# A change to a kernel

A Trainium2 kernel in raw Bass. Each change is traced through the code before it is run; then its result is given, and at the end why.

## The inputs

From the reference program:

~~~python
D_MODEL = 2048
BATCH = 1
SEQ = 512
DEPTH = 1
DEC_BATCH = 1
DEC_SEQ = 64
PAST_LEN = 256
CHUNK = 64
N_META = 16
EPS = 1e-6
MLSTM_H = 8
MLSTM_DH = 128
MLSTM_W = MLSTM_H * MLSTM_DH
HGRN_H = 4
HGRN_DK = 128
HGRN_DV = 128
HGRN_W = HGRN_H * HGRN_DV
RWKV_H = 8
RWKV_DH = 64
RWKV_W = RWKV_H * RWKV_DH
RWKV_RANK_W = 64
RWKV_RANK_A = 64
RWKV_GN_EPS = 64e-5
N_BRANCH = 3
A_SIZES = (MLSTM_W, MLSTM_W, MLSTM_W, MLSTM_H, MLSTM_H, MLSTM_W, MLSTM_W)
B_SIZES = (HGRN_H * HGRN_DK, HGRN_H * HGRN_DK, HGRN_W, HGRN_W)
C_SIZES = (RWKV_W, RWKV_W, RWKV_W, RWKV_RANK_W, RWKV_RANK_A, RWKV_W)
G_SIZES = (D_MODEL,) * N_BRANCH
A_COLS = sum(A_SIZES)
B_COLS = sum(B_SIZES)
C_COLS = sum(C_SIZES)
G_COLS = sum(G_SIZES)
N_IN = A_COLS + B_COLS + C_COLS + G_COLS
kernel_name = 'hybrid_mlstm_hgrn2_rwkv7_stream_step'
~~~

The reference program's inputs, by name, type and shape:

~~~text
x_prompt: float32 [1, 512, 2048]
x_sample: float32 [1, 64, 2048]
state_mlstm_C: float32 [1, 1, 8, 128, 128]
state_mlstm_n: float32 [1, 1, 8, 128]
state_mlstm_m: float32 [1, 1, 8]
state_hgrn_S: float32 [1, 1, 4, 128, 128]
state_rwkv_S: float32 [1, 1, 8, 64, 64]
cache_rwkv_shift: float32 [1, 1, 1, 2176]
meta_tokens: float32 [16, 2048]
norm_pre: float32 [1, 2048]
norm_post: float32 [1, 2048]
w_in: float32 [1, 2048, 15504]
mlstm_b_i: float32 [1, 8]
mlstm_b_f: float32 [1, 8]
mlstm_norm: float32 [1, 1024]
hgrn_lb_logits: float32 [1, 512]
hgrn_norm: float32 [1, 512]
rwkv_mu: float32 [1, 2176]
rwkv_w0: float32 [1, 512]
rwkv_w_up: float32 [1, 64, 512]
rwkv_a0: float32 [1, 512]
rwkv_a_up: float32 [1, 64, 512]
rwkv_k_k: float32 [1, 512]
rwkv_k_a: float32 [1, 512]
rwkv_r_k: float32 [1, 512]
rwkv_gn_g: float32 [1, 512]
rwkv_gn_b: float32 [1, 512]
w_proj_a: float32 [1, 1024, 2048]
w_proj_b: float32 [1, 512, 2048]
w_proj_c: float32 [1, 512, 2048]
w_out: float32 [1, 2048, 2048]
~~~

## The kernel

This version passes the check below. Parts that the changes do not touch are left out, as marked.

~~~python
from contextlib import ExitStack
import numpy as np
import concourse.bass as bass
from concourse import mybir
F32 = mybir.dt.float32
F32R = mybir.dt.float32r
ALU = mybir.AluOpType
ACT = mybir.ActivationFunctionType
AX = mybir.AxisListType
P = 128
D = 2048
KT = D // P
NS, NM, NP = 64, 16, 512
T = NS + NM + NP
# ... lines 15 to 150 left out
    def __add__(self, c):
        n = self.n
        return n.i * (n.per // 2 * self.k) + ((n.base + n.j) // 2 * self.k + c)
class Steps:
    def __init__(self, sem, names):
        self.sem, self.names, self.next = sem, names.split(), 0
        assert len(set(self.names)) == len(self.names)
    def after(self, i, step):
        return self.sem, i * len(self.names) + (self.names.index(step) + 1)
    def done(self, instruction, step):
        assert self.names[self.next % len(self.names)] == step, step
        self.next += 1
        return instruction.then_inc(self.sem, 1)
STEPS = {
    "setup_vector": """
        ones rows_clear i f f_size log_f b g m_max m m_ends ends low_mixed_step low_mixed low_1 low_2
        low_tanh scalar_args head_vectors""",
    "setup_scalar": """
        f_exp f_log m_rows low_exp low_last rows ends scalars""",
    "setup_tensor": """
        rows_turned ends_everywhere""",
    "setup_pool": """
        zeros cleared mlstm_cleared""",
    "mlstm_vector": """
        scalars n0 v_rows v_weighted decay_args probs state1 state2 state3 state4 states inside
        num den_size stats den den_inv aggr den_inv2 h_var h_scale h_unit n_out y""",
    "mlstm_scalar": """
        k_rows decays state_out""",
    "mlstm_tensor": """
        k_turned v_turned scores updates inside carried h_turned states_turned""",
    "mlstm_pool": """
        masked h_mean h_rstd""",
# ... lines 183 to 191 stand in the diff
        y_squares y_squares_hi y_log y_rstd state_out""",
    "rwkv_tensor": """
        ranks kk_lengths kk_turned bE_turned kE_turned bu_ uk_ yb_ yk_ turned0 au1 du1 v_turned turned1 au2 du2 turned2 au3
        du3 bonus_sums turned3 au4 du4 turned4 au5 du5 uk_v turned5 au6 du6 solved u_carried0 y_part0 state_part0 u_carried1 state_part1 y_part1
# ... lines 196 to 202 stand in the diff
        scaled4 args5 scaled5 args6 masked3 masked4 scaled6 masked5 masked6 state1 state2 state3 state4
        states z1 z2 gate o_unit y""",
    "hgrn_scalar": """
        soft log_f decay_exp end_exp exp0 exp1 exp2 k_rows exp3 exp4 exp5 v_rows exp6 o_sum0 o_sum1
        o_sum2 o_sum3 o_sum4""",
    "hgrn_pool": """
        o_mean o_rstd""",
    "hgrn_tensor": """
        pairs7 pairs0 k_turned pairs1 pairs2 pairs3 pairs4 v_turned pairs5 pairs6 updates outputs
        o_turned""",
    "row_hi": """
        a11 a12 s2 a22 s1 s3 s4""",
    "row_lo": """
        a11 a12 s2 a22 s1 s3 s4""",
    "row_sums": """
        s1 s2 s3 s4""",
    "row_products": """
        p1 p2 p6 p4 p5 p7 p3""",
    "row_copies": """
        p1""",
    "row_adds": """
        c11 u2 u5 u3 c22 c21 c12""",
    "row_sigmoids": """
        z o""",
    "row_gates": """
        silu both y""",
    "corner_sums": """
        b22 b22_12 t3 t2_part b21 t2 t4""",
    "corner_hi": """
        t3 t2 t4""",
    "corner_early_lo": """
        t3 t2""",
# ... lines 235 to 271 left out
def build(nc, x_all, w_stream, full_in, masks_in, vecs_in, low_in, c0_in, hgrn_s0, rwkv_s0, norm_post,
          y_prompt, y_sample, c_p, n_p, m_p, hs_p, rs_p, sh_p, c_s, n_s, m_s, hs_s, rs_s, sh_s):
    ctx = ExitStack()
    with ctx:
# ... lines 276 to 335 left out
        def halves(bank, n=HALF):
# ... lines 337 to 424 left out
        cz, cvv, bon, rh = (cv(T) for _ in range(4))
# ... lines 426 to 448 left out
        UU = cv(640, 10, 64)
# ... lines 450 to 457 left out
        ysb = UU[:, :, :].rearrange("p a b -> p (a b)")[:, 0:T]
# ... lines 459 to 467 left out
        yc, ysq, yv = cv(T), cv(T), cv(T)
        y_at = (x1_sums + 1280 + 1) // 2 * 2
        y_hi_r, y_lo_r = (tsum[:, a:a + T] for a in (y_at, y_at + T))
        bon_hi_r, bon_lo_r = tsum[:, 0:T], tsum[:, 2 * T:3 * T]
# ... lines 472 to 534 left out
        A_ = {k: steps(k) for k in ("mlstm_vector", "mlstm_scalar", "mlstm_tensor", "mlstm_pool")}
        C_ = {k: steps(k) for k in ("rwkv_vector", "rwkv_scalar", "rwkv_tensor", "rwkv_pool")}
        B_ = {k: steps(k) for k in ("hgrn_vector", "hgrn_scalar", "hgrn_tensor", "hgrn_pool")}
# ... lines 538 to 546 left out
        P_ = {k: steps(k) for k in ("merge_vector", "merge_scalar", "merge_tensor")}
# ... lines 548 to 781 left out
        def _(pe):
# ... lines 783 to 864 left out
            def turn_setup():
                pt, vt, at = S0["setup_tensor"], S0["setup_vector"], S0["setup_scalar"]
# ... lines 867 to 870 left out
            def setup_ends():
                pt, vt = S0["setup_tensor"], S0["setup_vector"]
                pe.wait_ge(*vt.after(0, "ends"))
                pt.done(mm(brb[:, 0:56], ones8[:, :], ME[0:8, :, :].rearrange("p a b -> p (a b)"), start=True, stop=True), "ends_everywhere")
            pt, vt, at, gt = (A_[k] for k in ("mlstm_tensor", "mlstm_vector", "mlstm_scalar", "mlstm_pool"))
            def turn_kv(N, i, last=None):
# ... lines 877 to 879 left out
                pe.wait_ge(*vt.after(i, "scalars"))
# ... lines 881 to 888 left out
            def scores(i, q_tile):
                pe.wait_ge(*at.after(i, "k_rows"))
                pe.wait_ge(*vt.after(i, "v_rows"))
# ... lines 892 to 896 left out
            def values(i):
                pe.wait_ge(*vt.after(i, "decay_args"))
                pe.wait_ge(*vt.after(i, "v_weighted"))
# ... lines 900 to 906 left out
                pe.wait_ge(*vt.after(i, "probs"))
# ... lines 908 to 911 left out
            def carried(i):
                pe.wait_ge(*vt.after(i, "states"))
# ... lines 914 to 917 left out
            def turn_h(i):
                pe.wait_ge(*vt.after(i, "h_unit"))
# ... lines 920 to 942 left out
            def turn_n():
                pe.wait_ge(*vt.after(NH_A - 1, "y"))
# ... lines 945 to 990 left out
                pe.wait_ge(*R_["copies"].after(p, "p1"))
                row_product(p, "p3", "s4", corner(KHI, THI))
            pe.wait_ge(*added(N_PAIRS - 1, "c21"))
            pt, vt, at, gt = (C_[k] for k in ("rwkv_tensor", "rwkv_vector", "rwkv_scalar", "rwkv_pool"))
            for i in range(NP_C):
                def N(j, i=i):
                    return C_N + C_RUN * i + j
                def ranks():
                    pe.wait_ge(ranks_in, 16 * i + 16)
                    if i:
                        pe.wait_ge(*at.after(i - 1, "state_out"))
                    else:
                        pe.wait_ge(states_out, 16 * (2 * NH_A + 2))
                    pe.wait_ge(*R_["adds"].after(N_PAIRS - 1, "c12"))
                    for h in range(2):
                        for m, bank in enumerate(br):
                            r = slice(64 * m, 64 * m + 64)
                            last = mm(bank[:, 512 * h:512 * h + HALF], low_w[r, :], low[r, HALF * h:HALF * h + HALF], start=True, stop=True)
                    pt.done(last, "ranks")
                def head_sums(bank, hi, lo, step=None):
                    for h in range(2):
                        tok = slice(HALF * h, HALF * h + HALF)
                        mm(bank[:, 512 * h:512 * h + HALF], blocks_r[:, :], hi[:, tok], start=True, stop=False)
                        last = mm(bank[:, 512 * h:512 * h + HALF], blocks_r[:, :], lo[:, tok], start=False, stop=True)
                    if step:
                        pt.done(last, step)
                def lengths():
                    pe.wait_ge(*at.after(i, "kk_squares"))
                    for h in range(2):
                        last = mm(bra[:, 512 * h:512 * h + HALF], blocks, ctmp[:, HALF * h:HALF * h + HALF], start=True, stop=True)
                    pt.done(last, "kk_lengths")
# ... lines 1022 to 1028 stand in the diff
                halves64 = [slice(0, 64), slice(64, 128)]
                late = [(h, c) for h in range(2) for c in range(1, NCH)]
                def span(c):
                    return slice(START[c], START[c] + P)
                def turn_to_rows(src, bank, step, ready):
                    pe.wait_ge(*vt.after(i, ready))
                    for c in range(NCH):
                        last = turn(bank[:, P * c:P * c + P], src[:, span(c)], ident)
                    pt.done(last, step)
                def pairs(lhs, rhs, step, free):
                    pe.wait_ge(*vt.after(i, "rh" if step == "yb_" else "kh"))
                    for f in free:
                        pe.wait_ge(*f)
                    for c in range(NCH):
                        for r, bank in zip(halves64, br):
                            last = mm(bank[:, P * c:P * c + P], lhs[r, span(c)], rhs[r, span(c)], start=True, stop=True)
                    pt.done(last, step)
                UNITS = [(2 * j + m, m) for j in range(5) for m in range(2)] + [(2 * j + m, 1 - m) for j in range(5) for m in range(2)]
                QUARTERS = [(2 * j + m, m ^ across) for j in range(5) for across in range(2) for m in range(2)]
                def place(q, m, crossed):
                    half, n = (q % 2, 5 * m + q // 2) if crossed else (m, q)
                    return halves64[half], n
                def a_d(lv, crossed):
                    for q, m in QUARTERS if crossed else UNITS:
                        r, (to, n) = halves64[m], place(q, m, crossed)
                        first = DD1[r, q, :].rearrange("p (b two w) -> p b two w", two=2, w=1 << lv)[:, :, 0, :]
                        last = mm(bra[to, JOIN_AT + 32 * n:JOIN_AT + 32 * n + 32], AT[r, q, r], first, start=True, stop=True)
                    pt.done(last, f"au{lv}")
                def d_a_d(lv, crossed):
                    for q, m in QUARTERS if crossed else UNITS:
                        r, (at_, n) = halves64[m], place(q, m, crossed)
                        d = DDP[at_, q // 2, r] if crossed else EE0[r, q, :]
# ... lines 1061 to 1063 left out
                def level_a_d(lv):
                    if lv == 1:
                        pe.wait_ge(*at.after(i, "t0"))
                    elif lv == LEVELS - 1:
                        pe.wait_ge(*vt.after(i, "w1"))
                        turn_squares(DD1, lv - 1)
                    else:
                        pe.wait_ge(*vt.after(i, "state0" if lv == 4 else f"inv{lv - 1}"))
# ... lines 1072 to 1081 left out
                def level_d_a_d(lv):
                    pe.wait_ge(*vt.after(i, f"low{lv}"))
# ... lines 1084 to 1099 left out
                def turn_first():
                    pe.wait_ge(*vt.after(i, "inv0"))
                    turn_squares(EE0, 0)
                def w1():
                    pe.wait_ge(*vt.after(i, "inv5"))
# ... lines 1105 to 1109 left out
                def solved():
                    pe.wait_ge(*vt.after(i, "inv6"))
# ... lines 1112 to 1118 left out
                def from_state(c):
                    pe.wait_ge(*vt.after(i, "tv" if c == 0 else f"state{c}"))
                    if c == 0:
                        pe.wait_ge(*at.after(i, "tk"))
                    n = LEN[c]
                    pt.done(mm(bra[0:n, 0:P], TKT[:, c, 0:n], DIAG[c % 2], start=True, stop=True), f"u_carried{c}")
                def to_state(c):
                    ut = utok.rearrange("p a b -> p (a b)")
                    heads = [slice(0, 64), slice(64, 128)]
                    def end_state():
                        L = LEN[c]
                        for key, o in ((c, 768), (5, 256)) if c == 0 else ((c, 768),):
                            for r in heads:
                                mm(bra[r, o:o + 64], bET[0:L, key, r], ut[0:L, r], start=True, stop=False)
                            for r in heads:
                                last = mm(bra[r, o:o + 64], kET[0:L, key, r], vT[0:L, c, r], start=False, stop=True)
                        pt.done(last, f"state_part{c}")
                    def output():
                        L, n = LEN[c], (NS if c == 0 else P)
                        for h, r in enumerate(heads):
                            mm(brb[r, 640 * h:640 * h + L], vT[0:L, c, r], KM[0:L, 5 * h + c, 0:L], start=True, stop=False)
                        for h, r in enumerate(heads):
                            mm(brb[r, 640 * h:640 * h + L], ut[0:L, r], BM[0:L, 5 * h + c, 0:L], start=False, stop=False)
                        for h, r in enumerate(heads):
                            last = mm(brb[r, 640 * h:640 * h + n], DIAG[c % 2][:, r], rh[:, START[c]:START[c] + n], start=False, stop=True)
                        pt.done(last, f"y_part{c}")
                    pe.wait_ge(*vt.after(i, f"u{c}"))
                    if c == 0:
                        output()
                        end_state()
                    else:
                        end_state()
# ... lines 1151 to 1160 stand in the diff
                    pt.done(turn(bra[:, 0:P], RST_END[:, :, :].rearrange("p a b -> p (a b)"), ident), "states_turned")
                product(N(0), {0: [lambda: pe.wait_ge(corner_hi, 1), lambda: pe.wait_ge(corner_lo, 1)], 15: [ranks]}, order=[*range(KH, KT), *range(KH)])
                product(N(1), {9: [lengths]})
                def turned_again(ready, src, bank, step, when):
                    pe.wait_ge(*at.after(i, ready))
                    turn_to_rows(src, bank, step, when)
                plan = [
                    (2, lambda: turn_to_rows(kkh, bra, "kk_turned", "kkh")),
                    (4, lambda: turn_to_rows(bE, brb, "bE_turned", "bE")),
                    (5, lambda: turned_again("kk_rows", kE, bra, "kE_turned", "kE")),
                ]
                free = (at.after(i, "bE_rows"), at.after(i, "kE_rows"))
                for block, name, lhs, rhs in ((7, "bu", bh, kkh), (10, "uk", kh, kkh), (13, "yb", bh, rh), (16, "yk", kh, rh)):
                    plan.append((block, lambda name=name, lhs=lhs, rhs=rhs, free=free: pairs(lhs, rhs, f"{name}_", free)))
                    free = (vt.after(i, name + "1"),)
                plan.append((19, turn_first))
                for lv, first, second in ((1, 22, 24), (2, 26, 27), (3, 29, 30), (4, 34, 35), (5, 37, 38), (6, 41, 44)):
                    plan.append((first, lambda lv=lv: level_a_d(lv)))
                    plan.append((second, lambda lv=lv: level_d_a_d(lv)))
                    if lv == 1:
                        plan.append((second, lambda: turn_to_rows(cvv, brb, "v_turned", "v")))
                plan += [(31, bonus), (39, w1), (46, solved)]
                block = 48
                for c in range(NCH):
                    plan += [(block, lambda c=c: from_state(c)), (block + 1, lambda c=c: to_state(c))]
                    block += 2
                plan += [(block + 2, means), (block + 5, turn_states), (block + 6, variances)]
                products([N(2), N(3), N(4), N(5)], plan, cols=[FULL_COLS, FULL_COLS, EVEN_COLS, EVEN_COLS])
            pt, vt, at = (B_[k] for k in ("hgrn_tensor", "hgrn_vector", "hgrn_scalar"))
            for i in range(NH_B):
                def N(j, i=i):
                    return B_N + B_RUN * i + j
# ... lines 1193 to 1203 left out
                def level_pairs(lv):
                    pe.wait_ge(*vt.after(i, f"scaled{lv}"))
# ... lines 1206 to 1213 left out
                def same_token():
                    pe.wait_ge(*vt.after(i, "k"))
# ... lines 1216 to 1218 left out
                def two_levels(lv):
                    if lv < 0:
                        same_token()
                    else:
                        pe.wait_ge(*vt.after(i, "masked0" if lv == 1 else f"scaled{lv + 1}"))
# ... lines 1224 to 1232 left out
                def outputs():
                    pe.wait_ge(*vt.after(i, "states"))
# ... lines 1235 to 1240 left out
                def turn_o():
                    pe.wait_ge(*vt.after(i, "o_unit"))
# ... lines 1243 to 1246 left out
                def turn_k():
                    pe.wait_ge(*vt.after(i, "khat"))
# ... lines 1249 to 1261 left out
            pt, vt, at = P_["merge_tensor"], P_["merge_vector"], P_["merge_scalar"]
            banks3 = [acc[0], acc[1], bra]
            RANGES = [range(0, 8), range(8, 12), range(12, 16)]
            def merge_pair(i):
                first = isinstance(i, int)
                for j in range(2):
# ... lines 1268 to 1270 left out
                    for b in range(3):
                        if j:
                            pe.wait_ge(*vt.after(i, f"part{b}_0"))
                        elif b == 2 and first:
                            pe.wait_ge(*B_["hgrn_vector"].after(NH_B - 1, "y"))
                        elif b == 2:
                            pe.wait_ge(*vt.after(i, "part0_0"))
# ... lines 1278 to 1294 left out
                pe.wait_ge(*vt.after(i, "part1_1"))
# ... lines 1296 to 1328 left out
        def _(act):
# ... lines 1330 to 1398 left out
            G, V, S, Q = (A_[k] for k in ("mlstm_tensor", "mlstm_vector", "mlstm_scalar", "mlstm_pool"))
# ... lines 1400 to 1526 left out
            G, V, S, Q = (C_[k] for k in ("rwkv_tensor", "rwkv_vector", "rwkv_scalar", "rwkv_pool"))
# ... lines 1528 to 1530 left out
            with looped(act, 0, NP_C) as i:
                def N(j):
                    return Num(C_N, C_RUN, i, j)
# ... lines 1534 to 1571 left out
                S.done(f(bon_hi_r, bon, ACT.Copy), "bonus_hi")
# ... lines 1573 to 1600 left out
                act.wait_ge(*Q.after(i, "square_zeros"))
# ... lines 1602 to 1604 left out
                for c in range(NCH):
                    act.wait_ge(*G.after(i, f"y_part{c}"))
                    for h in range(2):
                        r = slice(64 * h, 64 * h + 64)
                        last = f(ysb[r, START[c]:START[c] + LEN[c]], brb[r, 640 * h:640 * h + LEN[c]], ACT.Copy)
# ... lines 1610 to 1614 left out
                    elif c == NCH - 1:
                        act.wait_ge(*S.after(i, "out4"))
                        S.done(f(y_hi_r, ysb, ACT.Copy), "y_rows_hi")
                act.wait_ge(*V.after(i, "y_centred"))
                S.done(f(ysq, yc, ACT.Square), "y_squares")
                S.done(f(y_hi_r, yc, ACT.Square), "y_squares_hi")
# ... lines 1621 to 1629 left out
            G, V, S = (B_[k] for k in ("hgrn_tensor", "hgrn_vector", "hgrn_scalar"))
# ... lines 1631 to 1639 left out
                def N(j):
                    return B_N + B_RUN * i + j
# ... lines 1642 to 1704 left out
            G, V, S = P_["merge_tensor"], P_["merge_vector"], P_["merge_scalar"]
# ... lines 1706 to 1758 left out
        def _(dve):
            v = nc.vector
            def split_lo(m):
                s = SLOT_OF(m)
                dve.wait_ge(hi_done, m + 1)
                v.tensor_tensor(wlo[:, s, :], wraw[:, s, :], whi[:, s, :].bitcast(F32), ALU.subtract).then_inc(lo_done, 1)
# ... lines 1765 to 1797 left out
            split_lo(2)
# ... lines 1799 to 1827 left out
            split_lo(A_AT + 1)
# ... lines 1829 to 1848 left out
            G, V, S, Q = (A_[k] for k in ("mlstm_tensor", "mlstm_vector", "mlstm_scalar", "mlstm_pool"))
            dve.wait_ge(*S0["setup_pool"].after(0, "mlstm_cleared"))
            split_lo(A_AT + 2)
            def head(N, i, stores=None):
                def own(step):
                    dve.wait_ge(*V.after(i, step))
# ... lines 1855 to 1857 left out
                split_lo(N(3))
# ... lines 1859 to 1872 left out
                split_lo(N(4))
                dve.wait_ge(*G.after(i, "scores"))
                dve.wait_ge(*Q.after(i, "masked"))
# ... lines 1876 to 1891 left out
                split_lo(N(5))
# ... lines 1893 to 1919 left out
                dve.wait_ge(*Q.after(i, "h_rstd"))
# ... lines 1921 to 1947 left out
                def own(step):
                    dve.wait_ge(*S.after(c, step))
# ... lines 1950 to 2020 left out
            split_lo(G_AT + 3)
            corners(0)
            corners(1)
            split_lo(G_AT + 4)
            corners(2)
            split_lo(G_AT + 5)
# ... lines 2027 to 2042 left out
            for p in range(N_PAIRS):
# ... lines 2044 to 2064 left out
                if not top:
                    row_lo(p + 1, "a11")
                dve.wait_ge(*R_["adds"].after(p, "u2"))
                sum_row(p, "p5", u5_row, u2_row, "u5")
                if p and out_gates(p) is None and out_gates(p - 1) is not None:
                    gated(out_gates(p - 1))
                if top:
                    split_lo(C_N)
                else:
                    two_sums(p + 1)
                    third_sum(p + 1)
                sum_row(p, "p7", u3_row, u2_row, "u3")
                if not top:
                    row_lo(p + 1, "a12")
                dve.wait_ge(*R_["adds"].after(p, "u3"))
                dve.wait_ge(gates_out[1], 16 * (PLAIN // 2 + pairs_before(p, True)))
                if p >= 2:
                    dve.wait_ge(y_gated, 16 * pairs_before(p, False))
                sum_row(p, "p5", gbuf[1][:, TH:KEPT], u3_row, "c22")
                sum_row(p, "p4", gbuf[1][:, 0:TH], u3_row, "c21")
                if out_gates(p) is not None:
                    silu(out_gates(p))
                if top:
                    dve.wait_ge(corner_back[1], 16)
                    v.tensor_copy(xl[:, KLO, THI], saved[1]).then_inc(corner_lo, 1)
                sum_row(p, "p3", gbuf[0][:, TH:KEPT], u5_row, "c12")
            G, V, S, Q = (C_[k] for k in ("rwkv_tensor", "rwkv_vector", "rwkv_scalar", "rwkv_pool"))
            with looped(dve, 0, NP_C) as i:
                def N(j):
                    return Num(C_N, C_RUN, i, j)
                def own(step):
                    dve.wait_ge(*V.after(i, step))
# ... lines 2097 to 2103 stand in the diff
                v.tensor_scalar(pv[:, 16:18], pv[:, W0:A0 + 1], -1.0, None, ALU.mult)
                v.tensor_scalar(pv[:, KA1:KA1 + 1], pv[:, K_A:K_A + 1], -1.0, 1.0, ALU.mult, ALU.add)
                v.tensor_copy(PB[0][:, 0:1], pv[:, CACHE + 1:CACHE + 2])
# ... lines 2107 to 2112 stand in the diff
                own("ranks1")
                V.done(v.reciprocal(LL, LL), "decay")
                own("decay")
                V.done(v.tensor_scalar(cb, LL, -float(np.exp(-0.5)), None, ALU.mult), "log_decay")
                own("log_decay")
                V.done(v.tensor_tensor_scan(LL, mask("carry"), cb, 0.0, ALU.mult, ALU.add), "log_sums")
                own("log_sums")
                tt(kkh, LL, cb, ALU.subtract)
                tt(kE[:, 0:NS], LL[:, NS - 1:NS].to_broadcast([P, NS]), LL[:, 0:NS], ALU.subtract)
                tt(kE[:, NS:C0], LL[:, C0 - 1:C0].to_broadcast([P, NM]), LL[:, NS:C0], ALU.subtract)
                tt(kE[:, C0:T].rearrange("p (c n) -> p c n", c=4), LL[:, C0 + P - 1:T:P].unsqueeze(2).to_broadcast([P, 4, P]),
                   LL[:, C0:T].rearrange("p (c n) -> p c n", c=4), ALU.subtract, "log_decay_sums")
                own("streams_apart")
                dve.wait_ge(evac_done, N(0) + 1)
                dve.wait_ge(states_out, i * 64 + 16 * (2 * NH_A + 2))
                mixed(ck, PB[0], DD, pv[:, MU + 1:MU + 2], V, i, "k")
                own("k")
                V.done(v.tensor_scalar(kk, ck, pv[:, K_K:K_K + 1], None, ALU.mult), "kk_raw")
                V.done(v.reciprocal(ca, ca), "a")
                dve.wait_ge(*G.after(i, "kk_lengths"))
                V.done(v.tensor_scalar(split2(ctmp), halves(bra), 1e-24, None, ALU.max), "kk_floor")
                split_lo(N(2))
                own("a")
                V.done(v.tensor_scalar(cb, ca, pv[:, K_A:K_A + 1], pv[:, KA1:KA1 + 1], ALU.mult, ALU.add), "k_factor")
                own("k_factor")
                tt(ck, ck, cb, ALU.mult, "k_new")
                dve.wait_ge(*S.after(i, "kk_rsqrt"))
                v.tensor_copy(PB[0][:, 0:1], pv[:, CACHE + 2:CACHE + 3])
                tt(kk, kk, ctmp, ALU.mult, "kk")
                own("kk")
                dve.wait_ge(*S.after(i, "decay_exps"))
                tt(kkh, kkh, kk, ALU.mult, "kkh")
                tt(cb, kk, ca, ALU.mult, "b")
                own("b")
                tt(bE, kE, cb, ALU.mult, "bE")
                own("bE")
                tt(kE, kE, ck, ALU.mult, "kE")
                tt(bh, kh, cb, ALU.mult, "bh")
                own("bh")
                tt(kh, kh, ck, ALU.mult, "kh")
# ... lines 2153 to 2159 left out
                tt(rh, rh, cr, ALU.mult, "rh")
                V.done(v.scalar_tensor_tensor(out=bon, in0=cr, scalar=pv[:, R_K:R_K + 1], in1=ck, op0=ALU.mult, op1=ALU.mult), "bonus_terms")
                halves64 = [slice(0, 64), slice(64, 128)]
                def masked(dst, h, name, bank, after, step):
                    m = masks[:, CONST_AT[name][0]:CONST_AT[name][0] + 5 * P]
                    dve.wait_ge(*G.after(i, after))
                    tt(dst[:, 5 * h:5 * h + 5, :].rearrange("p a b -> p (a b)"), bank[:, 0:5 * P], m, ALU.mult, step)
                parts_of = bra[:, JOIN_AT:JOIN_AT + 320].rearrange("p (q n) -> p q n", q=10)
                def lower_parts(lv):
# ... lines 2169 to 2171 left out
                    if lv < LEVELS - 1:
                        last = tt(UU[:, :, 0:32], parts_of, masks[:, at:at + 32].unsqueeze(1).to_broadcast([P, 10, 32]), ALU.mult)
# ... lines 2174 to 2176 left out
                def subtract_parts(lv):
                    if lv < LEVELS - 1:
                        for m in range(2):
                            cols = DD1[:, m:10:2, :].rearrange("p q (b two w) -> p q b two w", two=2, w=1 << lv)[:, :, :, 0, :]
                            last = tt(cols, cols, parts_of[:, 5 * m:5 * m + 5, :].rearrange("p q (b w) -> p q b w", w=1 << lv), ALU.subtract)
                        if lv == LEVELS - 2:
                            V.done(last, "inv5_part")
                            own("inv5_part")
                            last = v.tensor_copy(DD1[64:128, 10, :], DD1[64:128, 0, :])
                    else:
                        for h in range(2):
                            last = v.tensor_scalar(DDT[0:64, 5 * h + 1:5 * h + 5, 64:128], bra[0:64, 256 * h:256 * h + 256].rearrange("p (q n) -> p q n", q=4),
                                                   -1.0, None, ALU.mult)
                    V.done(last, f"inv{lv}")
                own("bonus_terms")
                masked(AT, 0, "before", bra, "bu_", "bu0")
                masked(AT, 1, "before", brb, "bu_", "bu1")
                split_lo(N(3))
                masked(KTm, 0, "before", bra, "uk_", "uk0")
                masked(KTm, 1, "before", brb, "uk_", "uk1")
                masked(BM, 0, "causal", bra, "yb_", "yb0")
                masked(BM, 1, "causal", brb, "yb_", "yb1")
                up = CONST_AT["up"][0]
                own("bu1")
                for m, r in enumerate(halves64):
                    last = tt(UU[r, :, 0:32], AT[r, :, 64 * m + 1:64 * m + 64:2],
                              masks[r, up + 32 * m:up + 32 * m + 32].unsqueeze(1).to_broadcast([64, 10, 32]), ALU.mult)
                V.done(last, "low0")
                masked(KM, 0, "causal", bra, "yk_", "yk0")
                masked(KM, 1, "causal", brb, "yk_", "yk1")
                dve.wait_ge(*Q.after(i, "unit_blocks"))
                own("low0")
# ... lines 2209 to 2216 stand in the diff
                HALF_Z = T // 2
                for lv in range(1, LEVELS):
                    dve.wait_ge(*G.after(i, f"au{lv}"))
                    lower_parts(lv)
                    if lv == LEVELS - 1:
                        V.done(v.reciprocal(ybuf[:, HALF_Z:T], ybuf[:, HALF_Z:T]), "z2")
                    dve.wait_ge(*G.after(i, f"du{lv}"))
                    subtract_parts(lv)
                    if lv == 3:
                        dve.wait_ge(*G.after(i, "bonus_sums"))
                        V.done(v.tensor_tensor(split2(bon), halves(brb), split2(cvv), ALU.mult), "bonus")
                        dve.wait_ge(zero_states, 2)
                        v.tensor_copy(DIAG[0][0:64, 0:64], brb[0:64, 896:960])
                        V.done(v.tensor_copy(DIAG[0][64:128, 64:128], brb[64:128, 896:960]), "state0")
                    elif lv == 4:
                        dve.wait_ge(evac_done, N(3) + 1)
                        mixed(cz, PB[1], DD, pv[:, MU + 3:MU + 4], V, i, "z")
                    elif lv == 5:
                        dve.wait_ge(*G.after(i, "uk_v"))
                        own("z")
                        V.done(v.tensor_copy(W1[:, :, :].rearrange("p q n -> p (q n)"), bra[:, 0:640]), "w1")
                        dve.wait_ge(*S.after(i, "z_exp"))
                        V.done(v.tensor_scalar(ybuf[:, :], ybuf[:, :], 1.0, None, ALU.add), "z1")
                        own("z1")
                        V.done(v.reciprocal(ybuf[:, 0:HALF_Z], ybuf[:, 0:HALF_Z]), "z2_part")
                    elif lv == LEVELS - 1:
                        own("z2")
                        tt(cz, cz, ybuf[:, :], ALU.mult, "gate")
                        split_lo(N(5))
                dve.wait_ge(*G.after(i, "solved"))
                V.done(v.tensor_copy(TV[:, :, :].rearrange("p q n -> p (q n)"), bra[:, 0:640]), "tv")
                own("tv")
                ut = utok.rearrange("p a b -> p (a b)")
                for c in range(NCH):
                    n = NS if c == 0 else P
                    dve.wait_ge(*G.after(i, f"u_carried{c}"))
                    if c:
                        dve.wait_ge(*G.after(i, f"y_part{c - 1}"))
                    if c == 0:
                        v.tensor_scalar(ut[NS:C0, 0:P].rearrange("p (h n) -> p h n", h=2), TV[NS:C0, 0:6:5, :], -1.0, None, ALU.mult)
                    V.done(v.scalar_tensor_tensor(out=ut[0:n, 0:P].rearrange("p (h n) -> p h n", h=2), in0=bra[0:n, 0:P].rearrange("p (h n) -> p h n", h=2), scalar=-1.0,
                                                  in1=TV[0:n, c:c + 6:5, :], op0=ALU.mult, op1=ALU.subtract), f"u{c}")
                    dve.wait_ge(*G.after(i, f"state_part{c}"))
                    if c == 0:
                        for r in halves64:
                            last = v.tensor_copy(DIAG[1][r, r], bra[r, 256:320])
                        V.done(last, "state1")
                        for r in halves64:
                            last = v.scalar_tensor_tensor(out=RST_END[r, 1, :], in0=DIAG[0][r, r], scalar=eends[r, 0:1], in1=bra[r, 768:832],
                                                          op0=ALU.mult, op1=ALU.add)
                        V.done(last, "sample_state")
                    else:
                        own(f"state{c}")
                        if c == 1:
                            own("sample_state")
                        for r in halves64:
                            to = DIAG[(c + 1) % 2][r, r] if c < NCH - 1 else RST_END[r, 0, :]
# ... lines 2274 to 2286 stand in the diff
                V.done(v.tensor_scalar(yc, yc, pv[:, GN_G:GN_G + 1], pv[:, GN_B:GN_B + 1], ALU.mult, ALU.add), "y_affine")
                own("y_affine")
                tt(yc, yc, bon, ALU.add, "y_bonus")
                own("y_bonus")
                dve.wait_ge(y_out, i * 16 + 16 * NH_A)
                tt(ybuf[:, 0:NS], yc[:, 0:NS], cz[:, 0:NS], ALU.mult)
                tt(ybuf[:, NS:KEPT], yc[:, C0:T], cz[:, C0:T], ALU.mult, "y")
            sv = shifts[:, 0:32].rearrange("p (i j m) -> p j m i", j=4, m=2)
            pm = shpad[:, :].rearrange("p (m n) -> p m n", m=2)
            dve.wait_ge(*C_["rwkv_scalar"].after(NP_C - 1, "z_exp"))
            for j, at in ((0, 0), (1, 4), (2, 8), (3, 13)):
                v.tensor_copy(pm[:, :, at:at + 4], sv[:, j, :, :])
            E_["shift_vector"].done(v.tensor_copy(pm[:, :, 12:13], shifts[:, 32:34].unsqueeze(2)), "columns")
            G, V, S, Q = (B_[k] for k in ("hgrn_tensor", "hgrn_vector", "hgrn_scalar", "hgrn_pool"))
            def branch_lo(k):
                dve.wait_ge(y_hi, k + 1)
                v.tensor_tensor(xl[:, k, 0:KEPT], YIN[:, place[k], :], xh[:, k, 0:KEPT].bitcast(F32), ALU.subtract).then_inc(y_split, 1)
            def head(i, last_head=False):
                def N(j):
                    return B_N + B_RUN * i + j
                def own(step):
                    dve.wait_ge(*V.after(i, step))
                def regions(lv):
                    if lv < 4:
                        return [(0, T)]
                    return [(0, NS), (C0, T)] if lv < 6 else [(C0, T)]
                def level_args(lv):
                    w = 1 << lv
                    if lv:
                        own(f"scaled{lv - 1}")
                    for a, b in regions(lv):
                        A = AL[:, a:b].rearrange("p (n two w) -> p n two w", two=2, w=w)
# ... lines 2319 to 2324 left out
                split_lo(N(1))
# ... lines 2326 to 2351 left out
                split_lo(N(2))
# ... lines 2353 to 2395 left out
                split_lo(N(3))
# ... lines 2397 to 2418 left out
                split_lo(N(4))
# ... lines 2420 to 2426 left out
                split_lo(N(5))
# ... lines 2428 to 2446 left out
                dve.wait_ge(*Q.after(i, "o_rstd"))
# ... lines 2448 to 2463 left out
            G, V, S = P_["merge_tensor"], P_["merge_vector"], P_["merge_scalar"]
# ... lines 2465 to 2489 left out
            with looped(dve, 0, top) as i:
                for j in range(2):
                    split_lo(Num(PROJ_N, 2, i, j + 1))
                    merged(i, j, Num(PROJ_N, 2, i, j))
            split_lo(OUT_N - 1)
            merged(top, 0, OUT_N - 2)
            split_lo(OUT_N)
# ... lines 2497 to 2521 left out
            with looped(dve, 0, KT // 2) as i:
                for j in range(2):
                    split_lo(Num(OUT_N, 2, i, j + 2))
# ... lines 2525 to 2531 left out
            for m in range(6):
                split_lo(AGAIN_N + m + 2)
# ... lines 2534 to 2541 left out
            with looped(dve, 3, top) as i:
                for j in range(2):
                    split_lo(Num(AGAIN_N, 2, i, j + 2))
# ... lines 2545 to 2556 left out
        def _(pool):
# ... lines 2558 to 2576 left out
            pool.wait_ge(vecs_here, 16)
            g.tensor_copy(LOWP[:, 0:1], vec("low_cache"))
            S.done(g.memset(TK[:, 0, :], 0.0), "cleared")
            pool.wait_ge(*S0["setup_scalar"].after(0, "scalars"))
            pool.wait_ge(*S0["setup_vector"].after(0, "head_vectors"))
            g.memset(num[:, 0, :], 1.0)
            g.memset(aq[:, NS:C0], 0.0)
            g.memset(aggr[:, :, :], 1.0)
            g.memset(smA[:, :, :], 1.0)
            S.done(g.memset(vtok[:, :, P:P + 1], 1.0), "mlstm_cleared")
            G, V, Sc, Q = (A_[k] for k in ("mlstm_tensor", "mlstm_vector", "mlstm_scalar", "mlstm_pool"))
            pool.wait_ge(consts_here, 16)
            pool.wait_ge(masks_here, 16)
            with looped(pool, 0, NH_A) as i:
                m = mask("causal")
                pool.wait_ge(*Sc.after(i, "decays"))
                g.tensor_tensor(WW[0:C0, 0, 0:C0], WW[0:C0, 0, 0:C0], m[0:C0, 0:C0], ALU.mult)
                Q.done(g.tensor_tensor(WW[:, 1:5, :], WW[:, 1:5, :], m[:, P:2 * P].unsqueeze(1).to_broadcast([P, 4, P]), ALU.mult), "masked")
                pool.wait_ge(*V.after(i, "h_var"))
                Q.done(g.tensor_tensor(smA[:, 4, :], smA[:, 3, :], eps[:, :].to_broadcast([P, NCH]), ALU.add), "h_mean")
                pool.wait_ge(*Q.after(i, "h_mean"))
                Q.done(g.tensor_tensor(smA[:, 5, :], smA[:, 4, :], minus_half[:, :].to_broadcast([P, NCH]), ALU.pow), "h_rstd")
            G, V, Sc, Q = (C_[k] for k in ("rwkv_tensor", "rwkv_vector", "rwkv_scalar", "rwkv_pool"))
            pool.wait_ge(*R_["adds"].after(N_PAIRS - 1, "c12"))
            pool.wait_ge(*R_["gates"].after(NH_A - 1, "y"))
            for keys in (bET, kET):
                g.memset(keys[:, 0:6:5, :], 0.0).then_inc(zero_keys, 1)
            for state in DIAG:
                g.memset(state, 0.0).then_inc(zero_states, 1)
            with looped(pool, 0, NP_C) as i:
                pool.wait_ge(*G.after(i, "yk_"))
                unit = CONST_AT["levels"][0] + 64 * (LEVELS - 1)
# ... lines 2609 to 2614 stand in the diff
            g.memset(khtok[NS:C0, 0, :], 0.0).then_inc(zero_rows, 1)
            g.memset(khtok[0:NS, 5, :], 0.0).then_inc(zero_rows, 1)
            for i in range(NH_B):
                pool.wait_ge(*Sc.after(i, "o_sum4"))
                Q.done(g.tensor_scalar(small[:, 48:53], bss[:, 0, :], 1.0 / P, EPS, ALU.mult, ALU.add), "o_mean")
                pool.wait_ge(*Q.after(i, "o_mean"))
                Q.done(g.tensor_tensor(bss[:, 1, :], small[:, 48:53], minus_half[:, :].to_broadcast([P, NCH]), ALU.pow), "o_rstd")
            def row_scales(p, cols):
                a, b = cols
                g.tensor_scalar(small[:, 32 + a:32 + b], small[:, 24 + a:24 + b], 1.0 / D, EPS, ALU.mult, ALU.add).then_inc(out_means[p], 1)
                pool.wait_ge(out_means[p], 1)
                g.tensor_tensor(small[:, 40 + a:40 + b], small[:, 32 + a:32 + b], minus_half[:, :].to_broadcast([P, b - a]), ALU.pow).then_inc(out_rstd[p], 1)
            pool.wait_ge(out_sums[0], 2)
            row_scales(0, (0, 3))
            pool.wait_ge(out_sums[1], 1)
            row_scales(1, (3, 5))
_OUTS = [
    ("y_prompt", (1, NP, D)), ("y_sample", (1, NS, D)),
    ("c_p", (1, 1, 8, P, P)), ("n_p", (1, 1, 8, P)), ("m_p", (1, 1, 8)), ("hs_p", (1, 1, 4, P, P)),
    ("rs_p", (1, 1, 8, 64, 64)), ("sh_p", (1, 1, 1, 2176)),
    ("c_s", (1, 1, 8, P, P)), ("n_s", (1, 1, 8, P)), ("m_s", (1, 1, 8)), ("hs_s", (1, 1, 4, P, P)),
    ("rs_s", (1, 1, 8, 64, 64)), ("sh_s", (1, 1, 1, 2176)),
]
def _columns():
    aq, ak, av, ao, az = 0, 1024, 2048, 3088, 4112
    b, c, g = 5136, 7184, 9360
    at, gate = [None, c + 1536], 0
    for i in range(NH_A):
        at += [x + P * i for x in (ak, av, aq, ao, az)]
        at += [g + P * (gate + k) for k in range(A_GATES)]
        gate += A_GATES
    for i in range(NP_C):
# ... lines 2647 to 2705 left out
~~~

## The check

Each version is built for the chip and then run in the instruction-level simulator with its race detector on. The run must end, and the outputs must be finite and agree with the reference within bounds. A version can fail by a data race, a semaphore race, a deadlock, NaN or inf, wrong values, a read of memory that it has not written, or a refusal by the build. The simulator fills memory that was never written with NaN and refuses most reads of bytes that still belong to an earlier tile.

## Change 1, to the kernel above

~~~diff
--- before.py
+++ after.py
@@ -183,9 +183,9 @@
     "rwkv_vector": """
         vectors negated streams_apart ranks1 decay log_decay log_sums log_decay_sums k_step k kk_raw a kk_floor
         k_factor k_new kk kkh b bE kE bh kh r_step r end_decays rh bonus_terms bu0 bu1 uk0 uk1 yb0 yb1 low0
-        yk0 yk1 inv0_part inv0 bonus_lo v_step v low1 inv1 low2 inv2 low3 inv3 bonus state0 low4 inv4 z_step z low5 inv5_part inv5
+        yk0 yk1 inv0_part inv0 v_step v low1 inv1 low2 inv2 low3 inv3 bonus state0 low4 inv4 z_step z low5 inv5_part inv5
         w1 z1 z2_part low6 z2 inv6 gate tv u0 state1 sample_state u1 state2 u2 state3 u3 state4 u4 state5
-        y_rows_lo y_centred y_squares_lo y_unit y_affine y_bonus y""",
+        y_centred y_unit y_affine y_bonus y""",
     "rwkv_scalar": """
         rank_exps decay_exps kk_squares kk_log kk_rsqrt kk_rows bE_rows kE_rows bonus_hi t0 v_rows
         t1 t2 t3 t4 z_exp t5 tk out0 out1 out2 out3 out4 y_rows_hi
@@ -196,7 +196,7 @@
         u_carried2 state_part2 y_part2 u_carried3 state_part3 y_part3 u_carried4 state_part4 y_part4
         y_sums states_turned y_square_sums""",
     "rwkv_pool": """
-        unit_blocks square_zeros""",
+        unit_blocks square_zeros bonus_lo y_rows_lo y_squares_lo""",
     "hgrn_vector": """
         logit logit0 soft_inv softmax bound rest f1 f2 f3 f k log_copy log_sums end_args args0 scaled0 args1
         ends khat meta_from_zero scaled1 args2 scaled2 args3 masked7 masked0 scaled3 args4 masked1 masked2
@@ -1022,7 +1022,7 @@
                 def bonus():
                     pe.wait_ge(rwkv_in, 32 * i + 32)
                     pe.wait_ge(blocks_here, 1)
-                    pe.wait_ge(*vt.after(i, "bonus_lo"))
+                    pe.wait_ge(*gt.after(i, "bonus_lo"))
                     head_sums(brb, bon_hi_r, bon_lo_r)
                     last = turn(brb[:, 896:1024], r_in, ident)
                     pt.done(last, "bonus_sums")
@@ -1151,10 +1151,11 @@
                         pe.wait_ge(*at.after(i, f"out{c - 1}"))
                         output()
                 def means():
-                    pe.wait_ge(*vt.after(i, "y_rows_lo"))
+                    pe.wait_ge(*vt.after(i, "state5"))
+                    pe.wait_ge(*gt.after(i, "y_rows_lo"))
                     head_sums(bra, y_hi_r, y_lo_r, "y_sums")
                 def variances():
-                    pe.wait_ge(*vt.after(i, "y_squares_lo"))
+                    pe.wait_ge(*gt.after(i, "y_squares_lo"))
                     head_sums(brb, y_hi_r, y_lo_r, "y_square_sums")
                 def turn_states():
                     pe.wait_ge(*vt.after(i, "y_centred"))
@@ -2097,7 +2098,6 @@
                 def tt(out, a, b, op, step=None):
                     ins = v.tensor_tensor(out, a, b, op)
                     return V.done(ins, step) if step else ins
-                split_lo(N(1))
                 group = dve.snap(i * PAIR_VECS + VEC["pair"])
                 V.done(v.tensor_copy(pv[:, 0:PAIR_VECS], vecs[:, bass.ds(group, PAIR_VECS)]), "vectors")
                 own("vectors")
@@ -2107,6 +2107,7 @@
                 V.done(v.tensor_copy(PB[1][:, 0:1], pv[:, CACHE:CACHE + 1]), "negated")
                 v.memset(PB[0][:, NS + 1:NS + 2], 0.0)
                 V.done(v.memset(PB[1][:, NS + 1:NS + 2], 0.0), "streams_apart")
+                split_lo(N(1))
                 dve.wait_ge(*S.after(i, "rank_exps"))
                 v.tensor_scalar(LL, LL, 1.0, None, ALU.add)
                 V.done(v.tensor_scalar(ca, ca, 1.0, None, ALU.add), "ranks1")
@@ -2209,8 +2210,6 @@
                 tt(EE0[:, 0:10, 1::2], EE0[:, 0:10, 1::2], UU[:, :, 0:32], ALU.subtract, "inv0_part")
                 own("inv0_part")
                 V.done(v.tensor_copy(EE0[64:128, 10, :], EE0[64:128, 0, :]), "inv0")
-                dve.wait_ge(*S.after(i, "bonus_hi"))
-                tt(bon_lo_r, bon, bon_hi_r.bitcast(F32), ALU.subtract, "bonus_lo")
                 dve.wait_ge(evac_done, N(2) + 1)
                 mixed(cvv, PB[0], DD, pv[:, MU + 2:MU + 3], V, i, "v")
                 split_lo(N(4))
@@ -2274,13 +2273,10 @@
                             last = v.scalar_tensor_tensor(out=to, in0=DIAG[c % 2][r, r], scalar=eends[r, c + 1:c + 2], in1=bra[r, 768:832],
                                                           op0=ALU.mult, op1=ALU.add)
                         V.done(last, f"state{c + 1}")
-                dve.wait_ge(*S.after(i, "y_rows_hi"))
-                tt(y_lo_r, ysb, y_hi_r.bitcast(F32), ALU.subtract, "y_rows_lo")
                 split_lo(N(6))
                 dve.wait_ge(*G.after(i, "y_sums"))
                 V.done(v.scalar_tensor_tensor(out=split2(yc), in0=halves(bra), scalar=-1.0 / 64, in1=split2(ysb), op0=ALU.mult, op1=ALU.add), "y_centred")
-                dve.wait_ge(*S.after(i, "y_squares_hi"))
-                tt(y_lo_r, ysq, y_hi_r.bitcast(F32), ALU.subtract, "y_squares_lo")
+                own("state5")
                 dve.wait_ge(*S.after(i, "y_rstd"))
                 tt(yc, yc, yv, ALU.mult, "y_unit")
                 own("y_unit")
@@ -2609,6 +2605,12 @@
                 each = masks[:, unit:unit + 64].unsqueeze(1).to_broadcast([P, 10, 64])
                 Q.done(g.tensor_tensor(EE0[:, 0:10, :], each, each, ALU.mult), "unit_blocks")
                 Q.done(g.memset(DDT[:, :, :], 0.0), "square_zeros")
+                pool.wait_ge(*Sc.after(i, "bonus_hi"))
+                Q.done(g.tensor_tensor(bon_lo_r, bon, bon_hi_r.bitcast(F32), ALU.subtract), "bonus_lo")
+                pool.wait_ge(*Sc.after(i, "y_rows_hi"))
+                Q.done(g.tensor_tensor(y_lo_r, ysb, y_hi_r.bitcast(F32), ALU.subtract), "y_rows_lo")
+                pool.wait_ge(*Sc.after(i, "y_squares_hi"))
+                Q.done(g.tensor_tensor(y_lo_r, ysq, y_hi_r.bitcast(F32), ALU.subtract), "y_squares_lo")
             G, V, Sc, Q = (B_[k] for k in ("hgrn_tensor", "hgrn_vector", "hgrn_scalar", "hgrn_pool"))
             pool.wait_ge(*C_["rwkv_vector"].after(NP_C - 1, "y"))
             pool.wait_ge(*C_["rwkv_scalar"].after(NP_C - 1, "state_out"))
~~~

### Trace

1. The diff, hunk by hunk.
- STEPS rwkv_vector loses `bonus_lo`, `y_rows_lo` and `y_squares_lo`; rwkv_pool grows from 2 names to 5.
- PE `bonus` waits on the pool semaphore instead of the vector one, before brb is written and `bon_lo_r` read.
- PE `means` waits on vector `state5` and pool `y_rows_lo`; `variances` waits on pool `y_squares_lo`.
- DVE `split_lo(N(1))` moves from the top of the loop body to after `streams_apart` (wlo, hi_done, lo_done).
- DVE loses the `bonus_hi` wait and the subtraction into `bon_lo_r` (tsum).
- DVE loses the `y_rows_hi` and `y_squares_hi` waits and two subtractions into `y_lo_r`; it gains `own("state5")`.
- Pool gains three waits on the scalar semaphore and the three subtractions.

2. Step accounting. `done` asserts names in order. DVE now emits `inv0_part`, `inv0`, then `mixed(... "v")`, matching the new list; after `state5` it emits `y_centred`, `y_unit`, `y_affine`, `y_bonus`, `y`, also matching. Pool emits `unit_blocks`, `square_zeros`, `bonus_lo`, `y_rows_lo`, `y_squares_lo`. The pool values for i=0 are 1 to 5, for i=1 they are 6 to 10, for the last pair i=NP_C-1 they are 5i+1 to 5i+5. The waits use `i * len(self.names)`, so the ACT wait on `square_zeros` becomes 5i+2 by itself. `gt` in the PE rwkv section is bound to `rwkv_pool`, and `Sc` and `Q` are bound on Pool. Counts agree.

3. Operands of the new Pool work. `bon`, `bon_hi_r`, `bon_lo_r`, `ysb`, `ysq`, `y_hi_r` and `y_lo_r` are views from `cv` and tsum; the DVE, ACT and PE-input uses show SBUF storage. The Trainium skill's GPSIMD page bars PSUM, and none of the three operations has a PSUM operand: the bank results are read through `halves(bra)` on DVE only. The elementwise form with two inputs is one Pool already runs (`unit_blocks`). The output dtype of the tsum views is float32r, since `.bitcast(F32)` is applied on reading the hi views. The Trainium skill does not say that Pool may not write it. The subtraction itself is the same, with the same operands.

4. Bonus path, i=0. Does Pool read `bon` before it is written? DVE writes it at `bonus_terms`; ACT copies it in `S.done(f(bon_hi_r, bon, ACT.Copy), "bonus_hi")`, whose own input wait stands in left-out lines unaltered by the diff. Pool waits for `bonus_hi`, so both inputs follow from that chain. PE waits for pool `bonus_lo` before `head_sums(brb, bon_hi_r, bon_lo_r)`. DVE overwrites `bon` only after `G.after(i, "bonus_sums")`, which follows the Pool read. The read is closed on both sides.

5. The same path at i=1. Could Pool rewrite `bon_lo_r` while PE still reads it for i=0? Pool passed `G.after(i, "yk_")` at i=1. That matmul comes after the i=0 `bonus_sums` in PE order, and the TensorE page states that matmuls start and complete in program order. The old read is over. The same argument frees `y_lo_r` from the i=0 `y_square_sums`.

6. What did the old vector wait in `bonus` also cover? It implied `inv0` and the earlier DVE reads of brb (`yk1`). By block 31 PE has passed `level_d_a_d(3)` at block 30, which waits on vector `low3`, a later count. ACT's `v_rows` read of brb was not covered by `bonus_hi` before either, because `v_rows` follows `bonus_hi` in the scalar list. Nothing is lost there.

7. The wait removed on DVE before `mixed(cvv, ...)`. It ordered DVE after ACT's `bonus_hi`. Earlier ACT steps up to `kE_rows` are still implied: DVE waited on `bu_`, and `pairs` waits on `kE_rows`. The `bonus_hi` read of `bon` remains, and step 4 orders the next write of `bon`.

8. Mean path. ACT's `y_rows_hi` waits on `out4`, so all five pieces of `ysb` and then `y_hi_r` are complete when Pool subtracts. Is bra free for `means`? DVE reads bra[:, 768:832] for `state5`; previously `y_rows_lo` came later on the vector semaphore. The explicit `pe.wait_ge(*vt.after(i, "state5"))` replaces exactly that. DVE then reads bra and `ysb` at `y_centred` after `G.after(i, "y_sums")`, which PE reaches only after Pool, hence after ACT. `UU`, which `ysb` aliases, is next written by DVE in a later trip, so Pool's read is finished.

9. Square path. Pool overwrites `y_lo_r` a second time: could `y_sums` still be reading it? `y_sums` releases `y_centred`, that releases `y_squares_hi` on ACT, and that releases Pool. This also separates the two Pool writes by a semaphore chain, not just by queue order. `ysq` comes from `y_squares`, an earlier scalar count. PE's `variances` writes brb after Pool's step, so after ACT has read the output parts. DVE's `y_unit` waits for `y_rstd`, which takes its value from the variance sums through left-out ACT lines. `own("state5")` asks for a count below the already issued `y_centred`, so it cannot block.

10. Deadlock around Pool. It now stays inside trip i until `y_squares_hi`. Everything else it supplies in that trip, `unit_blocks` and `square_zeros`, is emitted first. `bonus_hi` stands before `t0` and before ACT's wait on `square_zeros`. `zero_keys` and `zero_states` come before the loop; the `khtok` clears came after a wait on the last rwkv `y`. For trip i+1, `yk_` is later than the variance sums on PE anyway. No cycle appears.

11. The moved `split_lo(N(1))`. Does anything between need it? The intervening lines use pv, vecs and PB with `own` waits only. PE's N(0) product uses weights whose lo half was made before (`split_lo(C_N)` for i=0, `split_lo(N(6))` of the previous trip). `rank_exps` is still awaited after the split, as before. Does losing the early `hi_done` wait expose pv or PB? In the previous trip DVE waited on `rank_exps`, `z_exp` and `y_rstd`, putting ACT's steps up to `y_rstd` behind it; the PB columns 0 and NS+1 are also read by DVE's own `mixed`. For i=0 any alias of PB with earlier row buffers stands in left-out lines, so a small doubt stays.

12. Weighing. No certain fault was found. Possible residues are an alias at i=0 behind the moved split and a dtype rule for Pool's float32r output; no printed line supports either. The riskiest new access is Pool's second write of `y_lo_r` against PE's read for `y_sums`, closed by `pool.wait_ge(*Sc.after(i, "y_squares_hi"))` through `y_centred`. The forecast is that the version passes.

Verdict before the run: it passes the check (chance of passing: 84 in 100).

### Result

The version passed the check.

## Why change 1 passed

A near version failed with a data race:

~~~text
PsumBankConflict: PSUM bank conflict (core 0): PE WRITE(branch0) and the earlier DVE READ(branch0) both use PSUM bank 5, partitions 0-31, and nothing orders them: the earlier instruction is DVE instruction #1138 and engine PE is only synchronized with DVE instructions through #1137.
[cut]
~~~

From that version to this one:

~~~diff
--- before.py
+++ after.py
@@ -1152,4 +1152,5 @@
                         output()
                 def means():
+                    pe.wait_ge(*vt.after(i, "state5"))
                     pe.wait_ge(*gt.after(i, "y_rows_lo"))
                     head_sums(bra, y_hi_r, y_lo_r, "y_sums")
~~~

The riskiest spot is PSUM `bra` at the end of the recurrence. For the last chunk DVE reads `bra[r, 768:832]` and completes `state5`. Then `means` makes PE write `bra` through `head_sums`, whose second half starts at column 512. With 512 fp32 to a bank, columns 512 and 768:832 share a bank, so the write must follow the read.

In the kernel before the change `y_rows_lo` was a DVE step placed after `state5`, so PE's single wait on it carried the read too. Moved to Pool, `y_rows_lo` is reached through `y_rows_hi`, `out4` and PE's own `y_part4`. That chain holds no DVE step after `u4`. `pe.wait_ge(*vt.after(i, "state5"))` restores the order.

The near version lacks just this line, and its run reports `PE WRITE(branch0)` against an earlier `DVE READ(branch0)`, bank 5, partitions 0-31, with PE synchronized only through #1137 and the read at #1138. The pair is likely `y_sums` against the first `state5` read; the message gives no step names.

The rule comes from the message and agrees with the Trainium skill's PSUM page, which has different engines on one bank and quadrant collide unless ordered.

The trace in hindsight. The forecast was right. Step 8 decided it: it named the `bra[:, 768:832]` read and the explicit `state5` wait that "replaces exactly that", which the near run confirms. One clause of step 3 is too narrow: bank results are not read through `halves(bra)` on DVE only, since ACT copies `brb` into `ysb` and DVE also reads `halves(brb)`; its conclusion, that no Pool operand is in PSUM, stands. Step 12 calls Pool's second write of `y_lo_r` the riskiest access; the near run shows the `bra` reuse of step 8 was the exposed one, and the pass shows that the `y_lo_r` chain of step 9 holds. Step 4 rested on a left-out wait before `bonus_hi`, step 6 on the unseen `v_rows` lines, step 9 on ACT lines for `y_rstd`, and step 11 on the bodies of `mixed` and the PB aliases. The pass settles the doubts of steps 3 and 11 for the build and simulator; on a chip they are not run.

To carry over. When a step moves from one engine to another, list the earlier work of the old engine that a wait on it also covered, above all reads of a PSUM bank that the waiting engine then overwrites, and check that each is still ordered.
